# A change to a kernel

A Trainium2 kernel in raw Bass. Each change is traced through the code before it is run; then its result is given, and at the end why.

## The inputs

From the reference program:

~~~python
D_MODEL = 1024
BATCH = 1
SEQ = 256
DEPTH = 1
GRID_W = 64
HEAD_DIM = 64
N_Q_HEADS = 8
N_KV_HEADS = 2
Q_PER_KV = N_Q_HEADS // N_KV_HEADS
ATTN_WIDTH = N_Q_HEADS * HEAD_DIM
KV_WIDTH = N_KV_HEADS * HEAD_DIM
ROPE_THETA = 10000.0
Q_BLOCK = 128
HYENA_WIDTH = D_MODEL // 2
HYENA_ORDER = 2
SHORT_CONV = 3
FILTER_EMB = 33
FILTER_HIDDEN = 64
FAST_DECAY_PCT = 0.3
SLOW_DECAY_PCT = 1.5
DECAY_TARGET = 1e-2
N_BRANCHES = 2
IN_COLS = 3 * HYENA_WIDTH + ATTN_WIDTH + 2 * KV_WIDTH + N_BRANCHES * D_MODEL
N_EXPERTS = 32
TOP_K = 4
D_FF = D_MODEL
SWIGLU_LIMIT = 7.0
SWIGLU_ALPHA = 1.702
MOE_BLOCK = 256
EPS = 1e-6
kernel_name = "hybrid_hyena_gqa_axialrope_moe_encoder"
_drawn_inputs = setup_inputs
def setup_inputs(seed: int = 0) -> dict:
    key = jax.random.key(seed)
    ks = jax.random.split(key, 32)
    f32 = jnp.float32
    def nrm(k, shape, scale):
        return jax.random.normal(k, shape, f32) * scale
    Dp = DEPTH
    return {
        "x": jax.random.normal(ks[0], (BATCH, SEQ, D_MODEL), f32),
        "norm1_g": 1.0 + nrm(ks[1], (Dp, D_MODEL), 0.02),
        "w_in": nrm(ks[2], (Dp, D_MODEL, IN_COLS), D_MODEL ** -0.5),
        "conv_w": nrm(ks[3], (Dp, SHORT_CONV, 3 * HYENA_WIDTH), SHORT_CONV ** -0.5),
        "conv_b": nrm(ks[4], (Dp, 3 * HYENA_WIDTH), 0.02),
        "filt_w1": nrm(ks[5], (Dp, FILTER_EMB, FILTER_HIDDEN), FILTER_EMB ** -0.5),
        "filt_b1": nrm(ks[6], (Dp, FILTER_HIDDEN), 0.1),
        "filt_freq1": 1.0 + nrm(ks[7], (Dp, FILTER_HIDDEN), 0.05),
        "filt_w2": nrm(ks[8], (Dp, FILTER_HIDDEN, FILTER_HIDDEN), FILTER_HIDDEN ** -0.5),
        "filt_b2": nrm(ks[9], (Dp, FILTER_HIDDEN), 0.1),
        "filt_freq2": 1.0 + nrm(ks[10], (Dp, FILTER_HIDDEN), 0.05),
        "filt_w3": nrm(ks[11], (Dp, FILTER_HIDDEN, HYENA_ORDER * 2 * HYENA_WIDTH), FILTER_HIDDEN ** -0.5),
        "filt_b3": nrm(ks[12], (Dp, HYENA_ORDER * 2 * HYENA_WIDTH), 0.02),
        "hyena_d": nrm(ks[13], (Dp, HYENA_ORDER, HYENA_WIDTH), 0.5),
        "q_norm_g": 1.0 + nrm(ks[14], (Dp, HEAD_DIM), 0.02),
        "k_norm_g": 1.0 + nrm(ks[15], (Dp, HEAD_DIM), 0.02),
        "w_hyena_up": nrm(ks[16], (Dp, HYENA_WIDTH, D_MODEL), HYENA_WIDTH ** -0.5),
        "w_attn_up": nrm(ks[17], (Dp, ATTN_WIDTH, D_MODEL), ATTN_WIDTH ** -0.5),
        "w_out": nrm(ks[18], (Dp, D_MODEL, D_MODEL), D_MODEL ** -0.5),
        "norm2_g": 1.0 + nrm(ks[19], (Dp, D_MODEL), 0.02),
        "router_w": nrm(ks[20], (Dp, D_MODEL, N_EXPERTS), D_MODEL ** -0.5),
        "router_b": nrm(ks[21], (Dp, N_EXPERTS), 0.01),
        "expert_w1": nrm(ks[22], (Dp, N_EXPERTS, D_MODEL, 2 * D_FF), D_MODEL ** -0.5),
        "expert_b1": nrm(ks[23], (Dp, N_EXPERTS, 2 * D_FF), 0.02),
        "expert_w2": nrm(ks[24], (Dp, N_EXPERTS, D_FF, D_MODEL), D_FF ** -0.5),
        "expert_b2": nrm(ks[25], (Dp, N_EXPERTS, D_MODEL), 0.02),
    }
def setup_inputs(seed=0):
    import zlib
    import numpy as np
    out = dict(_drawn_inputs(seed))
    spreads = {}
    factors = {'conv_b': 3.158,
     'filt_freq1': 3.629,
     'filt_freq2': 12.937,
     'filt_b3': 13.785,
     'q_norm_g': 4.266,
     'k_norm_g': 4.262,
     'expert_b1': 5.161,
     'expert_b2': 5.931}
    for name, (base, spread) in spreads.items():
        noise = np.random.default_rng([zlib.crc32(name.encode()), seed]).standard_normal(out[name].shape)
        drawn = base * np.exp(spread * noise) if base else spread * noise
        out[name] = __import__('jax').numpy.asarray(drawn.astype(out[name].dtype))
    for name, factor in factors.items():
        out[name] = (out[name] * factor).astype(out[name].dtype)
    return out
~~~

## The kernel

This version passes the check below. Parts that the changes do not touch are left out, as marked.

~~~python
from contextlib import ExitStack
import numpy as np
import concourse.bass as bass
from concourse import mybir
from concourse.alu_op_type import AluOpType as ALU
ACT = mybir.ActivationFunctionType
AX = mybir.AxisListType
F32 = mybir.dt.float32
F32R = mybir.dt.float32r
BF16 = mybir.dt.bfloat16
I32 = mybir.dt.int32
U32 = mybir.dt.uint32
ds = bass.ds
P = 128
T = 256
TT = T // P
D = 1024
KD = D // P
HW = 512
NH, NKV, HD = 8, 2, 64
QPK = NH // NKV
NE, TOPK = 32, 4
FF = 1024
EPS = 1e-6
LIMIT, ALPHA = 7.0, 1.702
FEMB, FHID = 33, 64
NDFT = 2 * T - 1
SLOTS = 64
SLOT = 2048
NSLOT = 16
CHUNKS = 12
GROUP = 4
TURNS = NE // GROUP
NLIST = 32
NWIN = T // SLOTS
PI = 3.14159274
PI_IN = 3.1415925
PI2_A, PI2_B, PI2_C = 6.28125, 1.9340515136718750e-03, 1.2556659146e-06
C_ID, C_TRI, C_IOTA, C_WK = 0, 128, 256, 512
C_COS, C_SIN, C_IOL, C_E, C_BASE, C_ID4, C_ONE, C_IOE = 514, 578, 642, 674, 675, 676, 708, 836
C_FEAT = 868
C_COLS = C_FEAT + T
def tables():
# ... lines 44 to 53 left out
    col = np.tile(np.arange(64, dtype=np.float32), T // 64)
# ... lines 55 to 61 left out
    c[:, C_ID4:C_ID4 + NE] = np.tile(np.eye(NE), (P // NE, 1))
# ... lines 63 to 81 left out
GROUPS = (
# ... lines 83 to 98 left out
BANK = {g: n % 8 for n, g in enumerate(GROUPS)}
BANK |= {"wo00": 0, "wo01": 1, "wo10": 2, "th00": 4, "th01": 5, "wo11": 3, "th10": 6, "th11": 7,
         "lg": 4, "lt": 5, "rk": 6, "lp": 5, "ls": 4}
ORDER = list(BANK)
NTH = {g: sum(BANK[x] == BANK[g] for x in ORDER[:n + 1]) for n, g in enumerate(ORDER)}
UNITS = [("v0", "z1"), ("v1", "z3"), ("q0", "q0"), ("q1", "q1"), ("kv", "kv1"), ("x10", "z5"), ("x11", "z7"),
         ("x20", "z9"), ("x21", "z11")] + [(f"gh{i}", f"gh{i}") for i in range(4)] + [(f"ga{i}", f"ga{i}") for i in range(4)]
UNIT = {name: n for n, (name, _) in enumerate(UNITS)}
UNIT_RAW, UNIT_HI, U_LO = (10, 11, 12), (13, 14), 15
U_HI = 10240
WIDE = {"hu": 8, "au": 4, "wo0": 10, "wo1": 12}
def hybrid_block(nc, x, norm1_g, w_in, conv_w, conv_b, filt_w1, filt_b1, filt_freq1, filt_w2,
                 filt_b2, filt_freq2, filt_w3, filt_b3, hyena_d, q_norm_g, k_norm_g, w_hyena_up,
                 w_attn_up, w_out, norm2_g, router_w, router_b, expert_w1, expert_b1, expert_w2,
                 expert_b2, c_tab, c_dft, c_decay, out):
    with ExitStack() as ctx:
        def sb(name, shape, dt=F32):
            return ctx.enter_context(nc.sbuf_tensor(name, shape, dt))
        def sem(name):
            return ctx.enter_context(nc.semaphore(name))
        ps = ctx.enter_context(nc.psum_tensor("ps", [P, 8, 512], F32))
# ... lines 120 to 127 left out
        dft = sb("dft", [P, 4 * T])
        b1p = sb("b1p", [P, 2 * FF], BF16)
        selB = sb("selB", [P, 2, SLOTS], BF16)
        sel = sb("sel", [P, TT, 2 * SLOTS], BF16)
# ... lines 132 to 148 left out
        olist = sb("olist", [1, 2 * NLIST + 8], I32)
        def ringw(slot, off, n, parts=P):
            return ring[0:parts, slot * SLOT + off:slot * SLOT + off + n]
        def sh(off, n, parts=P):
            return shared[0:parts, off:off + n]
        tri16, ones16, eb16 = c16[:, 0:P], c16[:, P:2 * P], c16[:, 2 * P:2 * P + 2]
        ident = tab[:, C_ID:C_ID + P]
        tri = tab[:, C_TRI:C_TRI + P]
        ones = tab[:, C_ONE:C_ONE + P]
        wk = [tab[:, C_WK + k:C_WK + k + 1] for k in range(2)]
        cs = [tab[:, C_COS + 32 * t:C_COS + 32 * t + 32] for t in range(2)]
        sn = [tab[:, C_SIN + 32 * t:C_SIN + 32 * t + 32] for t in range(2)]
        basis = [[dft[:, (2 * r + t) * T:(2 * r + t + 1) * T] for t in range(2)] for r in range(2)]
        decay = ringw(0, 0, 1024).rearrange("p (t n) -> p t n", t=2)
        dbc = ringw(0, 1024, 1024).rearrange("p (o n) -> p o n", o=2)
        fw3 = ringw(1, 0, 2048, FHID + 1)
        qz = ringw(1, 0, 2048).rearrange("p (h t) -> p h t", h=NH)
        zz = [ringw(2, 256 * i, 256) for i in range(8)] + [sh(12288 + 256 * i, 256) for i in range(4)]
        vT = ringw(3, 0, 1024).rearrange("p (t n) -> p t n", t=2)
        x1T = ringw(3, 1024, 1024).rearrange("p (t n) -> p t n", t=2)
        hk = ring[:, 4 * SLOT:6 * SLOT].rearrange("p (t o d n) -> p t o d n", t=2, o=2, d=2)
        probs = ring[:, 4 * SLOT:6 * SLOT].rearrange("p (t h s) -> p t h s", t=2, h=NH)
        g1b = ringw(4, 0, 1024)
        b1raw = ringw(3, 0, 2048, 96)
        u = ringw(6, 0, 2048).rearrange("p (t n) -> p t n", t=2)
        spec = ringw(6, 0, 2048).rearrange("p (r k n) -> p r k n", r=2, k=2)
        m7 = 7 * SLOT
        feats = ring[0:FEMB, m7:m7 + 256]
        h1 = ring[0:FHID, m7 + 256:m7 + 512]
        h2e = ring[0:FHID + 1, m7 + 512:m7 + 768]
        rope = ring[:, m7 + 768:m7 + 1280].rearrange("p (t a i) -> p t a i", t=2, a=8)
        kT = ring[:, m7 + 1280:m7 + 1536]
        vtok = ring[:, m7 + 1536:m7 + 1792].rearrange("p (t n) -> p t n", t=2)
        rows = ring[0:48, m7 + 1792:m7 + 1920]
        frow = ring[0:4, m7 + 1280:m7 + 1280 + FHID]
        fvec = ring[0:FHID, m7 + 1968:m7 + 1972]
        vecT = ring[:, m7 + 1920:m7 + 1968]
        m8_ = 8 * SLOT
        qn = [ring[:, m8_ + 640 * t:m8_ + 640 * t + 640].rearrange("p (h c) -> p h c", c=HD) for t in range(2)]
        mm4 = [ring[:, m8_ + 1280 + 256 * i:m8_ + 1536 + 256 * i].rearrange("p (h i) -> p h i", i=32) for i in range(4)]
        qr = [ring[:, m8_ + 2304 + 512 * t:m8_ + 2816 + 512 * t] for t in range(2)]
        kr = [ring[:, m8_ + 3328 + 128 * t:m8_ + 3456 + 128 * t] for t in range(2)]
        ptb = [ring[:, m8_ + 512 * i:m8_ + 512 * i + 512].rearrange("p (s t) -> p s t", s=2) for i in range(4)]
        fw1 = ring[0:FEMB, m8_ + 3584:m8_ + 3584 + 64]
        fw2 = ring[0:FHID, m8_ + 3648:m8_ + 3648 + 64]
        qkg = ring[:, m8_ + 3712:m8_ + 3840]
        farg = ring[0:FHID, m8_ + 3840:m8_ + 4096]
        kf = sh(0, 4096).rearrange("p (o r k n) -> p o r k n", o=2, r=2, k=2)
        ghy = sh(4096, 2048).rearrange("p (m t) -> p m t", m=8)
        gat = sh(6144, 2048).rearrange("p (m t) -> p m t", m=8)
        mT = sh(8192, 2048).rearrange("p (m t) -> p m t", m=8)
        uhi = uparts[:].rearrange("p (k t) -> p k t", k=8)
        ulo = ringr[:, (U_LO - 10) * SLOT:(U_LO - 9) * SLOT].rearrange("p (k t) -> p k t", k=8)
        x2z = zz[8:12]
        yat = sh(13312, 1024).rearrange("p (j t) -> p j t", j=4)
        sq = [sh(4096 + 640 * t, 640) for t in range(2)]
        fsum = sh(8192, 2048).rearrange("p (t o n) -> p t o n", t=2, o=2)
        absf = sh(0, 4096).rearrange("p (t o d n) -> p t o d n", t=2, o=2, d=2)
        habs = sh(6144, 1024).rearrange("p (o n) -> p o n", o=2)
        rinv = sh(7168, 1024).rearrange("p (o n) -> p o n", o=2)
        prod = sh(8192, 2048).rearrange("p (i n) -> p i n", i=4)
        frnd = sh(12288, 256, FHID)
        parts = shared[:, 0:3072].bitcast(BF16).rearrange("p (a t n) -> p a t n", a=3, t=2)
        b2raw = sh(3072, 1024, 96)
        hn = sh(4096, 2048).rearrange("p (t n) -> p t n", t=2)
        junk = sh(12288, 512)
        hot = sh(12288, 256).rearrange("p (t r e) -> p t r e", t=2, r=TOPK)
        maskf = sh(12544, 64).rearrange("p (t e) -> p t e", t=2)
        hnT = sh(6144, 2048).rearrange("p (k t) -> p k t", k=8)
        glu = sh(6144, 512).rearrange("p (b n) -> p b n", b=2)
        lin = sh(6656, 512).rearrange("p (b n) -> p b n", b=2)
        sig = sh(7168, 512).rearrange("p (b n) -> p b n", b=2)
        hact = sh(7680, 512).rearrange("p (b n) -> p b n", b=2)
        xg = sh(8192, 2048).rearrange("p (b k s) -> p b k s", b=2, k=8)
        resid = [sh(10240, 1024), sh(8192, 1024)]
        yab = sh(10240, 1024).rearrange("p (w n) -> p w n", w=2)
        g2b = sh(11264, 1024)
        hT = sh(12288, 512).rearrange("p (f s) -> p f s", f=4)
        selG = sh(12800, 2 * 3 * SLOTS).rearrange("p (t s) -> p t s", t=2)
        gT = sh(13312, 512).rearrange("p (w t) -> p w t", w=4)
        b2p = dft[:, 0:512].bitcast(BF16)
        rw = dft[:, 512:768].rearrange("p (k e) -> p k e", k=8)
# ... lines 231 to 236 left out
        in_name = {n: sem("in_" + n) for n in
                   ("g1b", "feats", "rows", "fw1", "fw2", "fw3", "b3", "fvec", "decay", "dft", "dbc", "qkg", "b1", "rw", "rb", "g2b", "b2")}
        in_unit = [sem(f"in_unit{i}") for i in range(3)]
        in_wide = {n: sem(f"in_{n}") for n in WIDE}
        unit_hi, unit_lo = sem("unit_rounded"), [sem(f"unit_rest{i}") for i in range(2)]
        uhi_ready = sem("u_rounded")
        q_left = sem("unit_q0_used")
        dve_step = sem("dve_step")
        pool_step = sem("pool_step")
# ... lines 246 to 264 left out
        p_ready = sem("probs_ready")
        b1_ready, b2_ready = sem("b1_parts_ready"), sem("b2_parts_ready")
        h_ss = sem("h_sumsq")
        h_var = sem("h_var")
# ... lines 269 to 292 left out
        def wait_filled(eng, g):
            eng.wait_ge(filled[BANK[g]], NTH[g])
        def wait_drained(eng, g):
            eng.wait_ge(drained[BANK[g]], NTH[g])
        def drains(ins, g):
            ins.then_inc(drained[BANK[g]], 1)
        def unit_raw(n):
            return ringw(UNIT_RAW[n % 3], 0, 2048)
        def unit_parts(n):
            return [ringr[:, (s - 10) * SLOT:(s - 9) * SLOT] for s in (UNIT_HI[n % 2], UNIT_RAW[n % 3])]
        def wait_unit_used(eng, n):
            if UNITS[n][0] == "q0":
                eng.wait_ge(q_left, 1)
            else:
                wait_filled(eng, UNITS[n][1])
        def chunk_src(e, part):
            if part < 8:
                src = expert_w1[0, ds(e, 1), P * part:P * part + P, :]
                return src.rearrange("o p n -> (o p) n")
            m = part - 8
            src = expert_w2[0, ds(e, 1), 2 * P * m:2 * P * (m + 1), :]
            return src.rearrange("o (k p) n -> p (o k) n", k=2)
        def slot_dst(slot, part):
            dst = ring[:, slot * SLOT:(slot + 1) * SLOT]
            return dst if part < 8 else dst.rearrange("p (k n) -> p k n", k=2)
        def take_parts(eng, t):
            eng.wait_ge(hi_ready, t + 1)
            eng.tensor_tensor(resid[t], hn[:, t, :], parts[:, 0, t, :], ALU.subtract).then_inc(res_ready[t], 1)
            if t == 0:
                third_part(eng, t)
        def third_part(eng, t):
            eng.wait_ge(mid16_ready, t + 1)
            eng.tensor_tensor(parts[:, 2, t, :], resid[t], parts[:, 1, t, :], ALU.subtract).then_inc(lo_ready[t], 1)
            eng.wait_ge(lo_ready[t], 1)
        def rest_of_unit(eng, n):
            eng.wait_ge(unit_hi, n + 1)
            rounded, rest = unit_parts(n)
            eng.tensor_tensor(rest, unit_raw(n), rounded.bitcast(F32), ALU.subtract).then_inc(unit_lo[n % 2], 1)
        NCH = NE * CHUNKS
        block = ctx.enter_context(nc.Block())
# ... lines 333 to 341 left out
            def load_unit(n):
                name = UNITS[n][0]
                if n >= 3:
                    wait_unit_used(sp, n - 3)
                c = c_kv if name == "kv" else cols[name[:-1]] + 256 * int(name[-1])
                sp.dma_start(unit_raw(n).rearrange("p (k n) -> p k n", k=8),
                             w_in[0, :, c:c + 256].rearrange("(k p) n -> p k n", p=P)).then_inc(in_unit[n % 3], 16)
# ... lines 349 to 363 left out
            def first(c):
                sp.dma_start(slot_dst(c, c % CHUNKS), chunk_src(c // CHUNKS, c % CHUNKS)).then_inc(ld[c], 16)
            def wait_used(e, before, part):
                if part == 7:
                    sp.wait_ge(h_full, e + 1)
                elif part == 11:
                    sp.wait_ge(y_full, e + 1)
                else:
                    sp.wait_ge(chunk_used, before + (part + 1 if part < 7 else part))
# ... lines 373 to 443 left out
        def _(pe):
            def begin(g):
                if NTH[g] > 1:
                    pe.wait_ge(drained[BANK[g]], NTH[g] - 1)
                return ps[:, BANK[g], :]
            def end(mm, g):
                mm.then_inc(filled[BANK[g]], 1)
            def wide(name):
                pe.wait_ge(in_wide[name], 32 if name == "au" else 16)
                return ring[:, WIDE[name] * SLOT:(WIDE[name] + 2) * SLOT].rearrange("p (k n) -> p k n", k=4)
            def unit(name):
                n = UNIT[name]
                pe.wait_ge(unit_lo[n % 2], n // 2 + 1)
                return [a.rearrange("p (k n) -> p k n", k=8) for a in unit_parts(n)]
            pe.wait_ge(in_ident, 16)
# ... lines 459 to 477 left out
            def project_tile(w, i, out_):
                whi, wlo = (a[:, :, i * P:(i + 1) * P] for a in w)
                for k in range(KD):
                    if out_ is z0_bank and k % 2 == 0:
                        wait_drained(pe, f"uT{k // 2}")
                    pe.matmul(out_, wlo[:, k, :], uhi[:, k, :], start=(k == 0), stop=False)
                    pe.matmul(out_, whi[:, k, :], ulo[:, k, :], start=False, stop=False)
                    mm = pe.matmul(out_, whi[:, k, :], uhi[:, k, :], start=False, stop=(k == KD - 1))
                return mm
            def project_z(name, first):
                w = unit(name)
                for i in range(2):
                    g = f"z{first + i}"
                    end(project_tile(w, i, begin(g)[:, 0:T]), g)
            def project_gate(g):
                w = unit(g)
                bk = begin(g)
                for i in range(2):
                    mm = project_tile(w, i, bk[:, i * T:(i + 1) * T])
                end(mm, g)
            def project_rows(w, t, out_):
                whi, wlo = w
                tok = slice(t * P, (t + 1) * P)
                for k in range(KD):
                    pe.matmul(out_, uhi[:, k, tok], wlo[:, k, :], start=(k == 0), stop=False)
                    pe.matmul(out_, ulo[:, k, tok], whi[:, k, :], start=False, stop=False)
                    mm = pe.matmul(out_, uhi[:, k, tok], whi[:, k, :], start=False, stop=(k == KD - 1))
                return mm
# ... lines 506 to 553 left out
            def turn_z(groups, first):
                for i in range(4):
                    wait_drained(pe, f"z{first + i}")
                for t in range(2):
                    bk = begin(groups[t])
                    for i in range(4):
                        mm = pe.transpose(bk[:, i * P:(i + 1) * P], zz[first + i][:, t * P:(t + 1) * P], ident)
                    end(mm, groups[t])
            def forward(prefix, y):
                for k in range(2):
                    for r in range(2):
                        g = f"{prefix}{r}{k}"
                        bk = begin(g)
                        for t in range(2):
                            mm = pe.matmul(bk, basis[r][t][:, k * P:(k + 1) * P], y[:, t, :], start=(t == 0), stop=(t == 1))
                        end(mm, g)
# ... lines 570 to 608 left out
            def turn_probs(j, h):
                g = f"pt{j}{h}"
                pe.wait_ge(p_ready, 8)
                bk = begin(g)
                for s in range(2):
                    for t in range(2):
                        mm = pe.transpose(bk[:, s * T + t * P:s * T + (t + 1) * P],
                                          probs[:, t, h * QPK + j, s * P:(s + 1) * P], ident)
                end(mm, g)
            def attend(j):
                bk = begin(f"pv{j}")
                for h in range(2):
                    wait_drained(pe, f"pt{j}{h}")
                for s in range(2):
                    for h in range(2):
                        mm = pe.matmul(bk[h * HD:(h + 1) * HD, 0:T], vtok[:, s, h * HD:(h + 1) * HD],
                                       ptb[2 * (j % 2) + h][:, s, :], start=(s == 0), stop=(s == 1))
                end(mm, f"pv{j}")
# ... lines 627 to 641 left out
            def up(load, groups, src, made):
                w = wide(load)
                for i in range(4):
                    bk = begin(groups[i])
                    for s in range(2):
                        for k in range(4):
                            m = 2 * i + s
                            if m == 0:
                                wait_drained(pe, f"{made}{k}")
                            mm = pe.matmul(bk[:, s * T:(s + 1) * T], w[:, k, m * P:(m + 1) * P], src[k],
                                           start=(k == 0), stop=(k == 3))
                    end(mm, groups[i])
# ... lines 654 to 656 left out
            def project_out(t, h):
                g = f"wo{t}{h}"
                bk = begin(g)
                for k in range(KD):
                    if k % 2 == 0 and (t, h) == (0, 0):
                        wait_drained(pe, f"ua{k // 2}")
                    w = wa if k < 4 else wb
                    mm = pe.matmul(bk, mT[:, k, t * P:(t + 1) * P], w[:, k % 4, h * 512:(h + 1) * 512],
                                   start=(k == 0), stop=(k == KD - 1))
                end(mm, g)
            def turn_hn(t):
                pe.wait_ge(hn_ready, t + 1)
                for i in range(2):
                    g = f"th{t}{i}"
                    bk = begin(g)
                    for k in range(4):
                        kk = 4 * i + k
                        mm = pe.transpose(bk[:, k * P:(k + 1) * P], hn[:, t, kk * P:(kk + 1) * P], ident)
                    end(mm, g)
# ... lines 676 to 680 left out
            for g in ("wo00", "wo01", "wo10", "wo11"):
                wait_drained(pe, g)
            pe.wait_ge(b1_ready, 1)
            pe.wait_ge(pads_ready, 1)
            for b in range(4):
                mm = pe.matmul(ps[:, b, :], zlhs[:], b1p[:, 0:512], start=True, stop=False, skip_group_check=True)
            mm.then_inc(comb, 1)
            turn_hn(1)
# ... lines 689 to 715 left out
            def gather(buf, half, use, ready, bank=tbk):
                pe.wait_ge(sel_ready, ready)
                pe.wait_ge(t_free, use)
                for k in range(4):
                    kk = 4 * half + k
                    for t in range(2):
                        for a in range(3):
                            mm = pe.matmul(bank[:, k * P:(k + 1) * P], parts[:, a, t, kk * P:(kk + 1) * P],
                                           sel[:, t, :], start=(t == 0 and a == 0), stop=(t == 1 and a == 2))
                mm.then_inc(t_full, 1)
            def hidden(pos, c0, nth, count, selected, gathered, cols):
                pe.wait_ge(selb_ready, selected)
                pe.wait_ge(h_used, count)
                for b in range(2):
                    for h in range(2):
                        c = 2 * b + h
                        pe.matmul(hid[h * 64:(h + 1) * 64, b, :], selB[:, pos, :], b1p[:, c * 512:(c + 1) * 512],
                                  start=True, stop=False, skip_group_check=True)
                pe.wait_ge(t_free, gathered)
# ... lines 735 to 746 left out
            def turn_hidden(use, count):
                pe.wait_ge(hact_ready, count)
                pe.wait_ge(t_free, use)
                for i in range(4):
                    mm = pe.transpose(tbk[:, i * P:(i + 1) * P], hact[:, i // 2, (i % 2) * P:(i % 2 + 1) * P], ident)
                mm.then_inc(t_full, 1)
# ... lines 753 to 775 left out
            def turn_gates(use, count):
                pe.wait_ge(selg_ready, count)
                pe.wait_ge(t_free, use)
                for w in range(2):
                    for t in range(2):
                        mm = pe.transpose(tbk[:, (2 * w + t) * P:(2 * w + t + 1) * P],
                                          selG[:, t, w * SLOTS:(w + 2) * SLOTS], ident)
                mm.then_inc(t_full, 1)
            def combine(ready, turned):
                pe.wait_ge(y_used, ready)
                pe.wait_ge(t_free, turned)
                for t in range(2):
                    for w in range(2):
                        pe.matmul(acc[t][w], gT[:, 2 * w + t, :], yab[:, w, :], start=False, stop=False,
                                  skip_group_check=True).then_inc(comb if t and w else added, 1)
# ... lines 791 to 835 left out
            OU = 2 + 10 * TURNS + 1
# ... lines 837 to 851 left out
                                      skip_group_check=True).then_inc(comb if t and w else added, 1)
        @block.scalar
        def _(act):
            act.wait_ge(dve_step, 2)
            act.activation(mark[:, 4:5], mark[:, 5:6], ACT.Sqrt)
            for t in range(2):
                act.wait_ge(in_x[t], 16)
                act.activation(u[:, t, :], xh[:, t, :], ACT.Square, accum_out=stat[:, t:t + 1]).then_inc(x_ss, 1)
            act.wait_ge(x_var, 1)
            act.activation(stat[:, 4:6], stat[:, 2:4], ACT.Sqrt).then_inc(x_std, 1)
            def round_unit(n):
                act.wait_ge(in_unit[n % 3], 16 * (n // 3 + 1))
                if n >= 2:
                    wait_unit_used(act, n - 2)
                act.copy(unit_parts(n)[0], unit_raw(n)).then_inc(unit_hi, 1)
            round_unit(0)
            for i in range(4):
                wait_filled(act, f"uT{i}")
                act.copy(uhi[:, 2 * i:2 * i + 2, :].rearrange("p k t -> p (k t)"), ps[:, BANK[f"uT{i}"], :]).then_inc(uhi_ready, 1)
            for g in range(3):
                act.dma_start(b1raw[32 * g:32 * g + 32, :], expert_b1[0]).then_inc(in_name["b1"], 16)
            act.dma_start(fw3[0:FHID, :], filt_w3[0]).then_inc(in_name["fw3"], 16)
            act.dma_start(fw3[FHID:FHID + 1, :], filt_b3).then_inc(in_name["b3"], 16)
            act.dma_start(decay.rearrange("p t n -> p (t n)"), c_decay).then_inc(in_name["decay"], 16)
            act.dma_start(dft[:], c_dft).then_inc(in_name["dft"], 16)
            for o in range(2):
                act.dma_start(dbc[:, o, :], hyena_d[0, o:o + 1, :].partition_broadcast(P)).then_inc(in_name["dbc"], 16)
            act.dma_start(qkg[:, 0:64], q_norm_g.partition_broadcast(P)).then_inc(in_name["qkg"], 16)
            act.dma_start(qkg[:, 64:128], k_norm_g.partition_broadcast(P)).then_inc(in_name["qkg"], 16)
            round_unit(1)
            act.wait_ge(f_arg, 1)
            act.activation(h1, farg, ACT.Sin).then_inc(f_out, 1)
            def scale_z(i):
                wait_drained(act, "vec")
                wait_filled(act, f"z{i}")
                act.activation(zz[i], ps[:, BANK[f"z{i}"], 0:T], ACT.Identity,
                               bias=vecT[:, 36 + i:37 + i], scale=vecT[:, 12 + i:13 + i]).then_inc(z_scaled, 1)
            scale_z(0)
            act.wait_ge(f_arg, 2)
            act.activation(h2e[0:FHID, :], farg, ACT.Sin).then_inc(f_out, 1)
            scale_z(1)
            round_unit(2)
            for i in range(2, 4):
                scale_z(i)
            round_unit(3)
            act.wait_ge(hk_ready, 2)
            for t in range(2):
                for c in range(4):
                    wait_drained(act, f"h{t}{c}")
                act.activation(absf[:, t], hk[:, t], ACT.Abs).then_inc(abs_ready, 1)
            round_unit(4)
            for t in range(2):
                wait_filled(act, f"q{t}")
                act.activation(sq[t][:, 0:512], ps[:, BANK[f"q{t}"], :], ACT.Square).then_inc(qk_sq, 1)
            round_unit(5)
            for t in range(2):
                wait_filled(act, f"kv{t}")
                act.activation(sq[t][:, 512:640], ps[:, BANK[f"kv{t}"], 0:128], ACT.Square).then_inc(qk_sq, 1)
            act.wait_ge(qk_var, 1)
            act.activation(stat[:, 28:48], stat[:, 8:28], ACT.Sqrt).then_inc(qk_std, 1)
            round_unit(6)
            for i in range(4, 8):
                scale_z(i)
                if i % 2:
                    round_unit(7 + (i - 5) // 2)
            act.wait_ge(b1_ready, 1)
            for g, dst in (("tv0", vT[:, 0, :]), ("tv1", vT[:, 1, :]), ("tx0", x1T[:, 0, :]), ("tx1", x1T[:, 1, :])):
                wait_filled(act, g)
                drains(act.copy(dst, ps[:, BANK[g], :]), g)
            act.wait_ge(qz_zero, 1)
            for t in range(2):
                g = f"tq{t}"
                wait_filled(act, g)
                src = ps[:, BANK[g], :].rearrange("p (j t) -> p j t", j=4)
                act.copy(qz[0:HD, 0:QPK, t * P:(t + 1) * P], src[0:HD])
                drains(act.copy(qz[HD:P, QPK:NH, t * P:(t + 1) * P], src[HD:P]), g)
            wait_filled(act, "tk")
            drains(act.copy(kT, ps[:, BANK["tk"], 0:T]), "tk")
            for i in range(8, 12):
                scale_z(i)
                if i % 2:
                    round_unit(9 + (i - 9) // 2)
            for t in range(2):
                for j in range(4):
                    g, i = f"sc{t}{j}", 2 * (4 * t + j)
                    act.wait_ge(mx_ready, 4 * t + j + 1)
                    for h in range(2):
                        ins = act.activation(probs[:, t, h * QPK + j, :], ps[:, BANK[g], h * T:(h + 1) * T], ACT.Exp,
                                             bias=smax[:, i + h:i + h + 1], accum_out=smax[:, 16 + i + h:17 + i + h])
                    drains(ins, g)
            def open_gate(groups, dst, first, last):
                for i, g in enumerate(groups):
                    wait_filled(act, g)
                    drains(act.activation(dst[:, 2 * i:2 * i + 2, :].rearrange("p m t -> p (m t)"), ps[:, BANK[g], :], ACT.Sigmoid), g)
                    if first + i <= last:
                        round_unit(first + i)
            open_gate([f"gh{i}" for i in range(4)], ghy, UNIT["gh2"], UNIT["ga1"])
            def take_probs(j):
                for h in range(2):
                    g = f"pt{j}{h}"
                    wait_filled(act, g)
                    drains(act.copy(ptb[2 * (j % 2) + h].rearrange("p s t -> p (s t)"), ps[:, BANK[g], :]), g)
# ... lines 954 to 983 left out
            def take_turn(dst, count, bank=7):
                act.wait_ge(t_full, count)
                act.copy(dst, ps[:, bank, :]).then_inc(t_free, 1)
            def gathered(buf, half):
                return xg[:, buf, 4 * half:4 * half + 4, :].rearrange("p k s -> p (k s)")
            gT_all = gT.rearrange("p w t -> p (w t)")
            hT_all = hT.rearrange("p f s -> p (f s)")
            def sigmoid(count):
                act.wait_ge(glu_ready, count)
                act.activation(sig, glu, ACT.Sigmoid, scale=ALPHA).then_inc(sig_ready, 1)
# ... lines 994 to 1014 left out
        def _(v):
            steps = [0]
            def link(ins):
                steps[0] += 1
                ins.then_inc(dve_step, 1)
                v.wait_ge(dve_step, steps[0])
# ... lines 1021 to 1045 left out
            v.wait_ge(u_ready, 2)
            rest_of_unit(v, 0)
            for i in range(4):
                v.wait_ge(uhi_ready, i + 1)
# ... lines 1050 to 1057 left out
            filter_arg("f1", 0, 1)
            rest_of_unit(v, 1)
            def outer_taps(i):
                v.wait_ge(z_scaled, i + 1)
                zp = ps[:, BANK[f"z{i}"], 0:T]
                link(v.scalar_tensor_tensor(zz[i][:, 1:T], zp[:, 0:T - 1], vecT[:, i:i + 1], zz[i][:, 1:T], ALU.mult, ALU.add))
                drains(v.scalar_tensor_tensor(zz[i][:, 0:T - 1], zp[:, 1:T], vecT[:, 24 + i:25 + i], zz[i][:, 0:T - 1],
                                              ALU.mult, ALU.add), f"z{i}")
            wait_drained(v, "vec")
            outer_taps(0)
            filter_arg("f2", 2, 2)
            outer_taps(1)
            rest_of_unit(v, 2)
            for i in range(2, 4):
                outer_taps(i)
            rest_of_unit(v, 3)
            v.wait_ge(in_name["decay"], 16)
            for t in range(2):
                for c in range(4):
# ... lines 1077 to 1079 left out
                    if t == 0 and c % 2:
                        wait_drained(v, g)
                        v.memset(hk[0:1, 0, c // 2, 1, :], 0.0).then_inc(hk_ready, 1)
            rest_of_unit(v, 4)
            v.wait_ge(abs_ready, 2)
            link(v.tensor_tensor(habs, absf[:, 0, :, 0, :], absf[:, 0, :, 1, :], ALU.add))
# ... lines 1086 to 1107 left out
                drains(v.tensor_tensor(qn[t][:, 0:NH, :], ps[:, BANK[f"q{t}"], :].rearrange("p (h c) -> p h c", c=HD),
                                       rs[:, 0:NH, :].to_broadcast([P, NH, HD]), ALU.mult), f"q{t}")
                link(v.tensor_tensor(qn[t][:, NH:NH + NKV, :], ps[:, BANK[f"kv{t}"], 0:128].rearrange("p (h c) -> p h c", c=HD),
                                     rs[:, NH:NH + NKV, :].to_broadcast([P, NKV, HD]), ALU.mult))
                drains(v.tensor_copy(vtok[:, t, :], ps[:, BANK[f"kv{t}"], 128:256]), f"kv{t}")
            def rotate(src, heads, tables, dst):
                x0, x1 = src[:, :, 0::2], src[:, :, 1::2]
                m = [a[:, 0:heads, :] for a in mm4]
                for n, x in enumerate((x0, x1, x0, x1)):
                    ins = v.tensor_tensor(m[n], x, tables[:, n:n + 1, :].to_broadcast([P, heads, 32]), ALU.mult)
                link(ins)
                per = heads // NKV
                view = [a.rearrange("p (g j) i -> p g j i", g=NKV) for a in m]
                out_ = dst.rearrange("p (j g c) -> p g j c", g=NKV, j=per)
                link(v.tensor_tensor(out_[:, :, :, 0::2], view[0], view[1], ALU.subtract))
                v.tensor_tensor(out_[:, :, :, 1::2], view[2], view[3], ALU.add).then_inc(qk_ready, 1)
                done[0] += 1
                v.wait_ge(qk_ready, done[0])
            done = [0]
            for o in range(2):
                wait_filled(v, f"nrm{o}")
                drains(v.reciprocal(rinv[:, o, :], ps[:, BANK[f"nrm{o}"], :]), f"nrm{o}")
            v.wait_ge(in_name["dbc"], 32)
            for o in range(2):
                wait_drained(v, f"nrm{o}")
                for k in range(2):
                    for r in range(2):
                        g = f"kf{o}{r}{k}"
                        wait_filled(v, g)
                        drains(v.scalar_tensor_tensor(kf[:, o, r, k, :], ps[:, BANK[g], :], wk[k], rinv[:, o, :],
                                                      ALU.mult, ALU.mult), g)
                        if r == 0:
                            wait_drained(v, g)
                            link(v.scalar_tensor_tensor(kf[:, o, 0, k, :], dbc[:, o, :], wk[k], kf[:, o, 0, k, :],
                                                        ALU.mult, ALU.add))
            v.memset(qz, 0.0).then_inc(qz_zero, 1)
            for t in range(2):
                rotate(qn[t][:, 0:NH, :], NH, rope[:, t, 0:4, :], qr[t])
                for i in range(4 + 2 * t, 6 + 2 * t):
                    outer_taps(i)
                if t == 1:
                    rest_of_unit(v, 8)
                rotate(qn[t][:, NH:NH + NKV, :], NKV, rope[:, t, 4:8, :], kr[t])
            def filter_product(prefix, o):
                for k in range(2):
                    yr, ys = (ps[:, BANK[f"{prefix}{r}{k}"], :] for r in range(2))
                    kr_, ks = kf[:, o, 0, k, :], kf[:, o, 1, k, :]
                    wait_filled(v, f"{prefix}0{k}")
                    v.tensor_tensor(prod[:, 0, :], yr, kr_, ALU.mult).then_inc(dve_step, 1)
                    steps[0] += 1
                    drains(v.tensor_tensor(prod[:, 2, :], yr, ks, ALU.mult), f"{prefix}0{k}")
                    wait_filled(v, f"{prefix}1{k}")
                    link(v.tensor_tensor(prod[:, 1, :], ys, ks, ALU.mult))
                    drains(v.tensor_tensor(prod[:, 3, :], ys, kr_, ALU.mult), f"{prefix}1{k}")
                    v.tensor_tensor(spec[:, 0, k, :], prod[:, 0, :], prod[:, 1, :], ALU.subtract).then_inc(spec_ready, 1)
                    wait_drained(v, f"{prefix}1{k}")
                    v.tensor_tensor(spec[:, 1, k, :], prod[:, 2, :], prod[:, 3, :], ALU.add).then_inc(spec_ready, 1)
                    v.wait_ge(spec_ready, 4 * o + 2 * k + 2)
            wait_drained(v, "kf111")
            filter_product("fa", 0)
            for i in range(8, 12):
                outer_taps(i)
                if i % 2:
                    rest_of_unit(v, 9 + (i - 9) // 2)
            for t in range(2):
                wait_drained(v, f"tx{t}")
                wait_filled(v, f"ia{t}")
                drains(v.tensor_tensor(vT[:, t, :], ps[:, BANK[f"ia{t}"], :], x1T[:, t, :], ALU.mult), f"ia{t}")
            def normalise(n):
                t, j = n // 4, n % 4
                wait_drained(v, f"sc{t}{j}")
                link(v.reciprocal(smax[:, 32 + 2 * (n % 4):34 + 2 * (n % 4)], smax[:, 16 + 2 * n:18 + 2 * n]))
                pr = probs[:, t, j::QPK, :]
                rs = smax[:, 32 + 2 * (n % 4):34 + 2 * (n % 4)].unsqueeze(2).to_broadcast([P, 2, T])
                v.tensor_tensor(pr, pr, rs, ALU.mult).then_inc(p_ready, 1)
                v.wait_ge(p_ready, n + 1)
            for n in range(8):
                g = f"sc{n // 4}{n % 4}"
                wait_filled(v, g)
                v.tensor_reduce(smax[:, 2 * n:2 * n + 2], ps[:, BANK[g], :].rearrange("p (h s) -> p h s", h=2), AX.X,
                                ALU.max, negate=True).then_inc(mx_ready, 1)
                if n >= 1:
                    normalise(n - 1)
            normalise(7)
            rest_of_unit(v, 12)
            rest_of_unit(v, 14)
            filter_product("fb", 1)
            rest_of_unit(v, 15)
            rest_of_unit(v, 16)
            for i in range(4):
                g = f"ib{i}"
                wait_filled(v, g)
                drains(v.tensor_tensor(x2z[i], ps[:, BANK[g], 0:T], x2z[i], ALU.mult), g)
            for i in range(4):
                g = f"uh{i}"
                wait_filled(v, g)
                wait_drained(v, f"gh{i}")
                drains(v.tensor_tensor(mT[:, 2 * i:2 * i + 2, :], ps[:, BANK[g], :].rearrange("p (m t) -> p m t", m=2),
                                       ghy[:, 2 * i:2 * i + 2, :], ALU.mult), g)
            for i in range(4):
                g = f"ua{i}"
                sl = slice(2 * i, 2 * i + 2)
                wait_filled(v, g)
                wait_drained(v, f"ga{i}")
                wait_drained(v, f"uh{i}")
# ... lines 1213 to 1268 left out
            def select(e, block, first=iota0):
                for t in range(2):
                    ins = v.tensor_scalar(sel[:, t, block * SLOTS:(block + 1) * SLOTS], first, rankm[:, t, ds(e, 1)], None, ALU.is_equal)
                return ins
            def select_gates(e, block, first=iota0):
                for t in range(2):
                    ins = v.tensor_scalar(selG[:, t, block * SLOTS:(block + 1) * SLOTS], first, rankm[:, t, ds(e, 1)],
                                          gate[:, t, ds(e, 1)], ALU.is_equal, ALU.mult)
                return ins
            def select_bias(pos_, e):
                v.tensor_scalar(selB[:, pos_, :], ones[:, 0:SLOTS], tab[:, ds(e + C_ID4, 1)], None, ALU.mult).then_inc(selb_ready, 1)
            def swiglu(count):
                v.wait_ge(h_full, count)
                hid = ps[:, 4:6, :]
                v.tensor_scalar(glu, hid[:, :, 0::2], LIMIT, None, ALU.min).then_inc(glu_ready, 1)
                v.tensor_scalar(lin, hid[:, :, 1::2], LIMIT, -LIMIT, ALU.min, ALU.max).then_inc(h_used, 1)
                v.wait_ge(glu_ready, count)
                v.wait_ge(h_used, count + 1)
                v.scalar_tensor_tensor(lin, lin, 1.0, glu, ALU.add, ALU.mult).then_inc(mid_ready, 1)
                v.wait_ge(mid_ready, count)
                v.wait_ge(sig_ready, count)
                v.tensor_tensor(hact, lin, sig, ALU.mult).then_inc(hact_ready, 1)
            def take_y(odd, count, combined):
                v.wait_ge(comb, combined)
                v.wait_ge(y_full, count)
                v.tensor_copy(yab[0:64, odd, :], ps[0:64, 6, :])
                v.tensor_copy(yab[64:P, 1 - odd, :], ps[64:P, 6, :]).then_inc(y_used, 1)
# ... lines 1296 to 1345 left out
                    part = xh[:, t, w * 512:(w + 1) * 512]
                    v.tensor_tensor(part, ps[:, 2 * t + w, :], part, ALU.add).then_inc(out_ready, 1)
        @block.gpsimd
        def _(pool):
            def link(ins, n):
                ins.then_inc(pool_step, 1)
                pool.wait_ge(pool_step, n)
            count = [0]
            def step(ins):
                count[0] += 1
                link(ins, count[0])
            def split(out_, raw, done):
                step(pool.memset(out_[96:P, :], 0.0))
                step(pool.tensor_copy(out_[0:96, :], raw))
                step(pool.tensor_tensor(raw, raw, out_[0:96, :], ALU.subtract))
                step(pool.tensor_copy(out_[32:64, :], raw[32:64, :]))
                step(pool.tensor_copy(out_[64:96, :], raw[64:96, :]))
                pool.tensor_tensor(out_[64:96, :], raw[64:96, :], out_[64:96, :], ALU.subtract).then_inc(done, 1)
                pool.wait_ge(done, 1)
            pool.wait_ge(in_name["b1"], 48)
            split(b1p, b1raw, b1_ready)
            for t in range(2):
                pool.wait_ge(abs_ready, t + 1)
                for o in range(2):
                    f, b = hk[:, t, o, 0, :], hk[:, t, o, 1, :]
                    pool.tensor_tensor(fsum[:, t, o, :], f, b, ALU.add).then_inc(pm_ready, 1)
                    pool.wait_ge(pm_ready, 4 * t + 2 * o + 1)
                    pool.tensor_tensor(b, f, b, ALU.subtract).then_inc(pm_ready, 1)
                    pool.wait_ge(pm_ready, 4 * t + 2 * o + 2)
            for n in (5, 6, 7, 11, 13):
                rest_of_unit(pool, n)
            pool.wait_ge(in_name["b2"], 48)
            split(b2p, b2raw, b2_ready)
            third_part(pool, 1)
_INS = ["x", "norm1_g", "w_in", "conv_w", "conv_b", "filt_w1", "filt_b1", "filt_freq1", "filt_w2",
        "filt_b2", "filt_freq2", "filt_w3", "filt_b3", "hyena_d", "q_norm_g", "k_norm_g",
        "w_hyena_up", "w_attn_up", "w_out", "norm2_g", "router_w", "router_b", "expert_w1",
        "expert_b1", "expert_w2", "expert_b2"]
def kernel(**inputs):
    import numpy as _np
    import concourse.bacc as _bacc
    from concourse import mybir as _mybir
    from concourse.bass_utils import run_bass_kernel_spmd as _run
    nc = _bacc.Bacc("TRN2", target_bir_lowering=False, num_devices=1)
    arrays, args = {}, []
    named = [(n, inputs[n]) for n in _INS]
    named += list(zip(("c_tab", "c_dft", "c_decay"), tables()))
    for name, value in named:
        a = _np.ascontiguousarray(value)
        arrays[f"in_{name}"] = a
        args.append(nc.dram_tensor(f"in_{name}", a.shape, _mybir.dt.from_np(a.dtype), kind="ExternalInput").ap())
    out = nc.dram_tensor("out_0", (1, T, D), F32, kind="ExternalOutput").ap()
# ... lines 1398 to 1401 left out
~~~

## The check

Each version is built for the chip and then run in the instruction-level simulator with its race detector on. The run must end, and the outputs must be finite and agree with the reference within bounds. A version can fail by a data race, a semaphore race, a deadlock, NaN or inf, wrong values, a read of memory that it has not written, or a refusal by the build. The simulator fills memory that was never written with NaN and refuses most reads of bytes that still belong to an earlier tile. The race detector takes semaphore waits and drains, with what follows from them, as order. Queue order serves between TensorE's matmuls and transposes, except in the row-tile case below; on another engine it does not order a compute instruction's write after an earlier compute instruction's read, whatever the distance. It also counts as data races, when nothing orders them, two engines on one PSUM bank and 32-partition quadrant, reads included; two matmuls from different row tiles of one tiling mode into one bank and quadrant; and two Pool instructions in which different Q7 cores both read or both write the same 16 partitions, the cores being counted from each operand's start partition. A wait on an engine's compute instruction covers its earlier compute instructions. Most reads of SBUF or PSUM bytes last written under another tensor's name are refused, padding included.

## Change 1, to the kernel above

~~~diff
--- before.py
+++ after.py
@@ -169,7 +169,6 @@
         hk = ring[:, 4 * SLOT:6 * SLOT].rearrange("p (t o d n) -> p t o d n", t=2, o=2, d=2)
         probs = ring[:, 4 * SLOT:6 * SLOT].rearrange("p (t h s) -> p t h s", t=2, h=NH)
         g1b = ringw(4, 0, 1024)
-        b1raw = ringw(3, 0, 2048, 96)
         u = ringw(6, 0, 2048).rearrange("p (t n) -> p t n", t=2)
         spec = ringw(6, 0, 2048).rearrange("p (r k n) -> p r k n", r=2, k=2)
         m7 = 7 * SLOT
@@ -208,6 +207,7 @@
         rinv = sh(7168, 1024).rearrange("p (o n) -> p o n", o=2)
         prod = sh(8192, 2048).rearrange("p (i n) -> p i n", i=4)
         frnd = sh(12288, 256, FHID)
+        b1raw = sh(12288, 2048, 96)
         parts = shared[:, 0:3072].bitcast(BF16).rearrange("p (a t n) -> p a t n", a=3, t=2)
         b2raw = sh(3072, 1024, 96)
         hn = sh(4096, 2048).rearrange("p (t n) -> p t n", t=2)
@@ -868,8 +868,6 @@
             for i in range(4):
                 wait_filled(act, f"uT{i}")
                 act.copy(uhi[:, 2 * i:2 * i + 2, :].rearrange("p k t -> p (k t)"), ps[:, BANK[f"uT{i}"], :]).then_inc(uhi_ready, 1)
-            for g in range(3):
-                act.dma_start(b1raw[32 * g:32 * g + 32, :], expert_b1[0]).then_inc(in_name["b1"], 16)
             act.dma_start(fw3[0:FHID, :], filt_w3[0]).then_inc(in_name["fw3"], 16)
             act.dma_start(fw3[FHID:FHID + 1, :], filt_b3).then_inc(in_name["b3"], 16)
             act.dma_start(decay.rearrange("p t n -> p (t n)"), c_decay).then_inc(in_name["decay"], 16)
@@ -889,6 +887,8 @@
             scale_z(0)
             act.wait_ge(f_arg, 2)
             act.activation(h2e[0:FHID, :], farg, ACT.Sin).then_inc(f_out, 1)
+            for g in range(3):
+                act.dma_start(b1raw[32 * g:32 * g + 32, :], expert_b1[0]).then_inc(in_name["b1"], 16)
             scale_z(1)
             round_unit(2)
             for i in range(2, 4):
@@ -914,7 +914,6 @@
                 scale_z(i)
                 if i % 2:
                     round_unit(7 + (i - 5) // 2)
-            act.wait_ge(b1_ready, 1)
             for g, dst in (("tv0", vT[:, 0, :]), ("tv1", vT[:, 1, :]), ("tx0", x1T[:, 0, :]), ("tx1", x1T[:, 1, :])):
                 wait_filled(act, g)
                 drains(act.copy(dst, ps[:, BANK[g], :]), g)
@@ -927,6 +926,7 @@
                 drains(act.copy(qz[HD:P, QPK:NH, t * P:(t + 1) * P], src[HD:P]), g)
             wait_filled(act, "tk")
             drains(act.copy(kT, ps[:, BANK["tk"], 0:T]), "tk")
+            act.wait_ge(b1_ready, 1)
             for i in range(8, 12):
                 scale_z(i)
                 if i % 2:
@@ -1124,11 +1124,10 @@
                 done[0] += 1
                 v.wait_ge(qk_ready, done[0])
             done = [0]
+            v.wait_ge(in_name["dbc"], 32)
             for o in range(2):
                 wait_filled(v, f"nrm{o}")
                 drains(v.reciprocal(rinv[:, o, :], ps[:, BANK[f"nrm{o}"], :]), f"nrm{o}")
-            v.wait_ge(in_name["dbc"], 32)
-            for o in range(2):
                 wait_drained(v, f"nrm{o}")
                 for k in range(2):
                     for r in range(2):
@@ -1142,11 +1141,12 @@
                                                         ALU.mult, ALU.add))
             v.memset(qz, 0.0).then_inc(qz_zero, 1)
             for t in range(2):
+                if t == 1:
+                    for i in range(4, 8):
+                        outer_taps(i)
+                    rest_of_unit(v, 7)
+                    rest_of_unit(v, 8)
                 rotate(qn[t][:, 0:NH, :], NH, rope[:, t, 0:4, :], qr[t])
-                for i in range(4 + 2 * t, 6 + 2 * t):
-                    outer_taps(i)
-                if t == 1:
-                    rest_of_unit(v, 8)
                 rotate(qn[t][:, NH:NH + NKV, :], NKV, rope[:, t, 4:8, :], kr[t])
             def filter_product(prefix, o):
                 for k in range(2):
@@ -1189,8 +1189,8 @@
                 if n >= 1:
                     normalise(n - 1)
             normalise(7)
-            rest_of_unit(v, 12)
-            rest_of_unit(v, 14)
+            rest_of_unit(v, 11)
+            rest_of_unit(v, 13)
             filter_product("fb", 1)
             rest_of_unit(v, 15)
             rest_of_unit(v, 16)
@@ -1362,8 +1362,6 @@
                 step(pool.tensor_copy(out_[64:96, :], raw[64:96, :]))
                 pool.tensor_tensor(out_[64:96, :], raw[64:96, :], out_[64:96, :], ALU.subtract).then_inc(done, 1)
                 pool.wait_ge(done, 1)
-            pool.wait_ge(in_name["b1"], 48)
-            split(b1p, b1raw, b1_ready)
             for t in range(2):
                 pool.wait_ge(abs_ready, t + 1)
                 for o in range(2):
@@ -1372,8 +1370,14 @@
                     pool.wait_ge(pm_ready, 4 * t + 2 * o + 1)
                     pool.tensor_tensor(b, f, b, ALU.subtract).then_inc(pm_ready, 1)
                     pool.wait_ge(pm_ready, 4 * t + 2 * o + 2)
-            for n in (5, 6, 7, 11, 13):
+            for n in (5, 6):
                 rest_of_unit(pool, n)
+                pool.wait_ge(unit_lo[n % 2], n // 2 + 1)
+            pool.wait_ge(in_name["b1"], 48)
+            split(b1p, b1raw, b1_ready)
+            for n in (12, 14):
+                rest_of_unit(pool, n)
+                pool.wait_ge(unit_lo[n % 2], n // 2 + 1)
             pool.wait_ge(in_name["b2"], 48)
             split(b2p, b2raw, b2_ready)
             third_part(pool, 1)
~~~

### Trace

1. Hunks in order.
 - (a) `b1raw` leaves ring slot 3 for `sh(12288, 2048, 96)`, words 12288..14335 of `shared`, partitions 0..95.
 - (b) The three `b1` DMAs on ACT move from behind the `uT` copies to behind the second `Sin`.
 - (c) `act.wait_ge(b1_ready, 1)` moves from before the `tv0` copy to before `scale_z(8)`.
 - (d) DVE waits `dbc` first, and the two `nrm` loops merge into one over `o`.
 - (e) DVE runs taps 4..7 and the rests of units 7 and 8 together, before the second q rotation.
 - (f) Before `filter_product("fb", 1)`, DVE takes units 11 and 13 instead of 12 and 14.
 - (g) Pool drops its leading `split(b1p...)`, does units 5 and 6 with waits, then the split, then units 12 and 14 with waits.

2. Place of `b1raw`. `yat = sh(13312, 1024)` also ends at 14336, so the slice stays inside `shared`, and SBUF use does not grow. Sharers of these words are `frnd` (12288..12543), `zz[8..11]` (12288..13311), `yat` (13312..14335), and the later `junk`, `hot`, `maskf`, `hT`, `selG`, `gT`. `g2b` and `yab` end at or below 12288. All are the same tensor name, and the DMAs fill all 96 rows before the read.

3. Can the DMA overwrite `frnd` while DVE uses it? ACT issues the DMAs after `act.wait_ge(f_arg, 2)`. `frnd` belongs to `filter_arg`, which is partly left out; its second and last printed call is `filter_arg("f2", 2, 2)`, and ACT reads the finished `farg` after that same wait. A wait on a DVE instruction covers earlier DVE ones, so uses feeding `farg` are covered. The printed lines show no later `frnd` use.

4. Does Pool read `b1raw` only after it lands? Three DMAs give 16 each and Pool waits `in_name["b1"]` for 48, the whole sum. The Trainium skill's page on DMA bandwidth and descriptors says only the full increment of 16 means all data has landed, and warns that intermediate counts on a shared semaphore prove nothing. 48 is the full total of everything that increments it, so no partial mix can satisfy it.

5. Do later writers wait for Pool's reads? `scale_z(8)` writes `zz[8]` from word 12288. ACT now runs `act.wait_ge(b1_ready, 1)` just before it. That increment is on the last `tensor_tensor` of `split`, and the five steps before it are each waited through `pool_step`. The writes to `yat` are in lines left out; ACT's later work is behind this wait, and `take_probs` needs the scores and `gh` gates that come after `scale_z(11)` on ACT. Slot 3 now has no `b1raw`, so the `tv`/`tx` copies into `vT` and `x1T` lose nothing by going unguarded.

6. Is the moved ACT wait a cycle? Pool's split needs units 5 and 6. ACT does `round_unit(5)` and `round_unit(6)` before `scale_z(4)`, ahead of the wait. The DMAs are issued earlier still, and the `pm_ready` loop needs only `abs_ready`. Nothing Pool needs lies behind ACT's wait.

7. `nrm` loop. For o=0 DVE waits `nrm0`, writes `rinv[:, 0]`, waits it drained, then consumes four `kf0` groups; o=1 repeats. `kf` is 0..4095, `habs` is 6144..7167 and `rinv` 7168..8191, so writing `kf[:, 0]` before `nrm1` fills does not touch PE's `habs` input.

8. Could `kf0` sit in the bank of `nrm1`, so that PE waits for a drain DVE has postponed? Banks repeat every 8 groups and the group list is left out. With `nrm0` at n and `nrm1` at n+1, one `kf0` group would have to be n+9. That needs four groups between `nrm1` and `kf0`. `z4` cannot be among them: eight `kf` groups after `z4` would reuse its bank, which DVE drains only after all `kf`, and the earlier version would stop. `habs` follows `rest_of_unit(v, 4)`, whose rounding waits `q_left`, so q0 is already projected. At most `q1`, `kv0`, `kv1` fit between, and the last `kf0` then lands at n+8, the bank of `nrm0`, already drained. No cycle.

9. DVE order. Old: q0, taps 4 and 5, k0, q1, taps 6 and 7, unit 8, k1. New: q0, k0, taps 4..7, units 7 and 8, q1, k1. Scratch `mm4` is reused by back-to-back rotations, but each `rotate` ends with `v.wait_ge(qk_ready, done[0])`, which covers its reads. The `qk_ready` increments keep the order q0, k0, q1, k1.

10. Can taps 6..7 or unit 8 wait on q1? `z6`, `z7` come from unit 6, whose rest Pool makes without DVE. `round_unit(7)` follows `scale_z(5)`, and `round_unit(8)` follows `scale_z(7)` and needs `z7` filled. A PE wait on the third `qk_ready` before `z6` would close a cycle. PE's main sequence is left out; ACT drains `z4..z7`, then `tv`, `tx`, `tq`, `tk`, in agreement with z first. No printed line shows the cycle.

11. `unit_lo` counts. Odd units arrive 1, 3 (DVE), 5 (Pool), 7, 9, 11, 13, 15 (DVE); even ones 0, 2, 4 (DVE), 6 (Pool), 8, 10 (DVE), 12, 14 (Pool), 16 (DVE). Can the engines swap increments? `round_unit(n)` waits for unit n-2 to be used, and PE used it after its `unit_lo` wait, so increments of one parity are chained. Pool's new waits are 5: `unit_lo[1]` ≥ 3; 6: `unit_lo[0]` ≥ 4; 12: ≥ 7; 14: ≥ 8. Each equals the count including its own increment.

12. Units 11 and 13 on DVE. ACT rounds 11 after `gh0` and after every score exponential, so `normalise(7)` is reachable first. DVE's 11 lets PE fill `gh2`; ACT then rounds 13. DVE formerly waited there for `unit_hi` 15, which needs `gh3`; now it waits for 14, a weaker demand. Pool's 12 follows round 12 after `gh1`, and 14 follows `gh3`, which needs 12. The chain runs forward.

13. Pool neighbours. `split` starts with `out_[96:P]`, counted from another core than a 128-partition operand. The Trainium skill's GPSIMD page says consecutive Pool instructions are not a barrier between the Q7 cores and asks for a semaphore wait. The new waits after units 6 and 14 stand before both splits, and `split` ends on `pool.wait_ge(done, 1)`. `pool_step` counts continue through `count[0]`. `b2p` is now written after unit 14, later than the former unit 13, so `dft` is held no shorter.

14. Forecast: no fault is found. The riskiest access is the `b1raw` load over `frnd` and under `zz[8]`; it closes with `act.wait_ge(f_arg, 2)` before and `act.wait_ge(b1_ready, 1)` after. The remaining doubt is PE's unprinted order around q1 and `z6`. The version should pass.

Verdict before the run: it passes the check (chance of passing: 85 in 100).

### Result

The version passed the check.

## Why change 1 passed

A near version failed with a data race:

~~~text
RaceCondition: Serialization hazard (Pool instruction with Q7 core 6 writing SBUF partitions 96-111 then Pool instruction with Q7 core 0 writing SBUF partitions 96-111): the earlier instruction is Pool instruction #15 and engine Pool is only synchronized with Pool instructions through #13 when the current instruction issues; two Q7 cores both reading, or both writing, the same 16 SBUF partitions at the same time can corrupt data and hang the Pool engine (seen on trn2 hardware). Make the Pool engine wait for the earlier instruction's completion before it issues the current one.
Earlier instruction:
[cut]
~~~

From that version to this one:

~~~diff
--- before.py
+++ after.py
@@ -1373,8 +1373,10 @@
             for n in (5, 6):
                 rest_of_unit(pool, n)
+                pool.wait_ge(unit_lo[n % 2], n // 2 + 1)
             pool.wait_ge(in_name["b1"], 48)
             split(b1p, b1raw, b1_ready)
             for n in (12, 14):
                 rest_of_unit(pool, n)
+                pool.wait_ge(unit_lo[n % 2], n // 2 + 1)
             pool.wait_ge(in_name["b2"], 48)
             split(b2p, b2raw, b2_ready)
~~~

The easiest place to break is on Pool. `rest_of_unit(pool, 6)` writes all 128 partitions from start 0, so core 6 writes 96-111. The split's first instruction, `step(pool.memset(out_[96:P, :], 0.0))`, starts at 96, so core 0 writes 96-111. `pool.wait_ge(in_name["b1"], 48)` stands between them but waits only for DMAs that need nothing from unit 6. In the passing version `pool.wait_ge(unit_lo[n % 2], n // 2 + 1)`, here `unit_lo[0]` ≥ 4, puts completion between the two.

The near version lacks exactly those waits. Its message reports core 6 then core 0 on 96-111, with Pool known complete only through #13 when the earlier one is #15. Two unwaited instructions fit units 5 and 6 after the waited `pm_ready` loop. Units 12 and 14 after the waited `b1p` split fit the same gap, but unit 14 is the eighteenth Pool compute instruction in the printed code, too late for #15. So the pair is most likely unit 6 and the `b1p` memset; the message does not name it.

The rule, from the message, is that two Pool instructions in which different Q7 cores both read, or both write, the same 16 partitions need a wait for the earlier one's completion, or an explicit drain, between them. The GPSIMD page says consecutive Pool instructions are no barrier between cores. In the kernel before the change the `b1p` split came first on Pool. Its `b2p` split followed unit 13 with only `pool.wait_ge(in_name["b2"], 48)`, likely ordered through what that load waited for; its issue is left out.

On a chip. No chip run of this version is shown, and a pass in the simulator leaves that open.

The trace in hindsight. Step 13 decided it: it saw that `out_[96:P]` counts cores from another start and that the new waits stand before both splits, which is the hazard the near run reports. One clause is false: step 10 says that ACT drains `z4..z7`, but ACT only scales them in `scale_z`, and `outer_taps` on DVE increments their drained counts. Its conclusion does not rest on that. Recounted: `unit_lo` targets 3, 4, 7 and 8 for units 5, 6, 12 and 14, three loads making 48, and `b1raw` ending at word 14335 all hold.

Step 8 (group positions), step 10 (PE order around `z6`) and the `yat` part of step 5 rested on left-out lines; step 3 leaned on the partly left-out `filter_arg`. The pass settles, for the simulator, that no cycle closes there and that nothing races on `b1raw`.

To carry over. When Pool work is reordered so that an instruction over all 128 partitions comes before one whose operand starts at partition 96, check for a completion wait on the first between them; a wait on an unrelated DMA does not order them.
